# A change to a kernel

A Trainium2 kernel in Tile. Each change is traced through the code before it is run; then its result is given, and at the end why.

## The reference

~~~python
import jax, jax.numpy as jnp
from jax import lax
import numpy as np
D_MODEL = 2048
BATCH = 1
SEQ = 256
DEPTH = 1
CHUNK = 64
MEM_LEN = 256
D_MIX = D_MODEL
D_POOL = D_MIX // 2
POOL_WINDOWS = (2, 4, 8, 16)
N_POOL_GROUPS = len(POOL_WINDOWS)
POOL_GROUP = D_POOL // N_POOL_GROUPS
D_GLA = D_MIX - D_POOL
GLA_HEADS = 4
GLA_DV = D_GLA // GLA_HEADS
GLA_DK = GLA_DV // 2
D_GLA_K = GLA_HEADS * GLA_DK
GLA_GATE_RANK = 16
GLA_GATE_TEMP = 16.0
XATTN_HEADS = 4
XATTN_HEAD_DIM = D_MODEL // XATTN_HEADS
D_FF = ((8 * D_MODEL // 3 + 255) // 256) * 256
RMS_EPS = 1e-6
IN_SPLITS = (D_POOL,
             D_POOL + D_GLA_K,
             D_POOL + 2 * D_GLA_K,
             D_POOL + 2 * D_GLA_K + D_GLA,
             D_POOL + 2 * D_GLA_K + 2 * D_GLA)
IN_COLS = D_POOL + 2 * D_GLA_K + 2 * D_GLA + GLA_GATE_RANK
kernel_name = "hymba_pool_gla_macaron_memxattn"
def rms_norm(x, gain):
    xf = x.astype(jnp.float32)
    y = xf * lax.rsqrt(jnp.mean(xf * xf, axis=-1, keepdims=True) + RMS_EPS)
    return (y * gain.astype(jnp.float32)).astype(x.dtype)
def swiglu(h, w_gate, w_up, w_down):
    return (jax.nn.silu(h @ w_gate) * (h @ w_up)) @ w_down
def pool_mixer(u, pool_w, pool_scale):
    b, s, _ = u.shape
    uf = u.astype(jnp.float32).reshape(b, s, N_POOL_GROUPS, POOL_GROUP)
    cs = jnp.cumsum(uf, axis=1)
    count = jnp.arange(1, s + 1, dtype=jnp.float32)
    diffs = []
    for g, w in enumerate(POOL_WINDOWS):
        cs_g = cs[:, :, g]
        lagged = jnp.pad(cs_g, ((0, 0), (w, 0), (0, 0)))[:, :s]
        mean = (cs_g - lagged) / jnp.minimum(count, float(w))[None, :, None]
        diffs.append(mean - uf[:, :, g])
    d = jnp.stack(diffs, axis=2).astype(u.dtype)
    y = jnp.einsum('bsgc,gcd->bsgd', d, pool_w)
    return y.reshape(b, s, D_POOL) * pool_scale
def gla_mixer(q, k, v, g, a_lr, w_a2, b_a, head_norm):
    b, s, _ = q.shape
    nc = s // CHUNK
    dt = v.dtype
    log_a = jax.nn.log_sigmoid((a_lr @ w_a2 + b_a).astype(jnp.float32)) / GLA_GATE_TEMP
    def chunks(t, d):
        return t.astype(jnp.float32).reshape(b, nc, CHUNK, GLA_HEADS, d)
    qc = chunks(q, GLA_DK) * (GLA_DK ** -0.5)
    kc = chunks(k, GLA_DK)
    vc = chunks(v, GLA_DV)
    cum = jnp.cumsum(chunks(log_a, GLA_DK), axis=2)
    b_end = cum[:, :, -1:]
    k_dec = kc * jnp.exp(b_end - cum)
    q_dec = qc * jnp.exp(b_end)
    scores = jnp.einsum('bnihk,bnjhk->bnhij', qc, k_dec)
    o_intra = jnp.einsum('bnhij,bnjhv->bnihv', scores, vc)
    def step(state, xs):
        q_c, k_c, v_c, decay_c = xs
        o = jnp.einsum('bihk,bhkv->bihv', q_c, state)
        state = decay_c[..., None] * state + jnp.einsum('bjhk,bjhv->bhkv', k_c, v_c)
        return state, o
    xs = (jnp.moveaxis(q_dec, 1, 0), jnp.moveaxis(k_dec, 1, 0),
          jnp.moveaxis(vc, 1, 0), jnp.moveaxis(jnp.exp(b_end[:, :, 0]), 1, 0))
    s0 = jnp.zeros((b, GLA_HEADS, GLA_DK, GLA_DV), jnp.float32)
    _, o_inter = lax.scan(step, s0, xs)
    o = o_intra + jnp.moveaxis(o_inter, 0, 1)
    o = o * lax.rsqrt(jnp.mean(o * o, axis=-1, keepdims=True) + RMS_EPS)
    o = o.reshape(b, s, D_GLA) * head_norm.astype(jnp.float32)
    return o.astype(dt) * jax.nn.silu(g)
def mem_cross_attention(h, mem_h, w_q, w_kv, w_o):
    b, s, _ = h.shape
    q = (h @ w_q).reshape(b, s, XATTN_HEADS, XATTN_HEAD_DIM)
    kv = (mem_h @ w_kv).reshape(b, mem_h.shape[1], 2, XATTN_HEADS, XATTN_HEAD_DIM)
    k, v = kv[:, :, 0], kv[:, :, 1]
    logits = jnp.einsum('bshd,bmhd->bhsm', q, k).astype(jnp.float32) * (XATTN_HEAD_DIM ** -0.5)
    p = jax.nn.softmax(logits, axis=-1).astype(v.dtype)
    o = jnp.einsum('bhsm,bmhd->bshd', p, v).reshape(b, s, D_MODEL)
    return o @ w_o
def setup_inputs(seed: int = 0) -> dict:
    key = jax.random.key(seed)
    ks = jax.random.split(key, 32)
    def dense(k, shape, fan_in):
        return jax.random.normal(k, shape, jnp.float32) * (fan_in ** -0.5)
    def gain(k, shape):
        return 1.0 + 0.02 * jax.random.normal(k, shape, jnp.float32)
    L = DEPTH
    return {
        "x": jax.random.normal(ks[0], (BATCH, SEQ, D_MODEL), jnp.float32),
        "mem": jax.random.normal(ks[1], (BATCH, MEM_LEN, D_MODEL), jnp.float32),
        "ffn1_norm": gain(ks[2], (L, D_MODEL)),
        "ffn1_w_gate": dense(ks[3], (L, D_MODEL, D_FF), D_MODEL),
        "ffn1_w_up": dense(ks[4], (L, D_MODEL, D_FF), D_MODEL),
        "ffn1_w_down": dense(ks[5], (L, D_FF, D_MODEL), D_FF),
        "mix_norm": gain(ks[6], (L, D_MODEL)),
        "w_in": dense(ks[7], (L, D_MODEL, IN_COLS), D_MODEL),
        "pool_w": dense(ks[8], (L, N_POOL_GROUPS, POOL_GROUP, POOL_GROUP), POOL_GROUP),
        "pool_scale": 1.0 + 0.1 * jax.random.normal(ks[9], (L, D_POOL), jnp.float32),
        "gla_w_a2": dense(ks[10], (L, GLA_GATE_RANK, D_GLA_K), GLA_GATE_RANK),
        "gla_b_a": 0.1 * jax.random.normal(ks[11], (L, D_GLA_K), jnp.float32),
        "gla_head_norm": gain(ks[12], (L, D_GLA)),
        "w_out": dense(ks[13], (L, D_MIX, D_MODEL), D_MIX),
        "xattn_norm": gain(ks[14], (L, D_MODEL)),
        "mem_norm": gain(ks[15], (L, D_MODEL)),
        "xattn_w_q": dense(ks[16], (L, D_MODEL, D_MODEL), D_MODEL),
        "xattn_w_kv": dense(ks[17], (L, D_MODEL, 2 * D_MODEL), D_MODEL),
        "xattn_w_o": dense(ks[18], (L, D_MODEL, D_MODEL), D_MODEL),
        "ffn2_norm": gain(ks[19], (L, D_MODEL)),
        "ffn2_w_gate": dense(ks[20], (L, D_MODEL, D_FF), D_MODEL),
        "ffn2_w_up": dense(ks[21], (L, D_MODEL, D_FF), D_MODEL),
        "ffn2_w_down": dense(ks[22], (L, D_FF, D_MODEL), D_FF),
        "final_norm": gain(ks[23], (D_MODEL,)),
    }
def reference(x, mem, ffn1_norm, ffn1_w_gate, ffn1_w_up, ffn1_w_down, mix_norm, w_in,
              pool_w, pool_scale, gla_w_a2, gla_b_a, gla_head_norm, w_out,
              xattn_norm, mem_norm, xattn_w_q, xattn_w_kv, xattn_w_o,
              ffn2_norm, ffn2_w_gate, ffn2_w_up, ffn2_w_down, final_norm):
    for l in range(DEPTH):
        x = x + 0.5 * swiglu(rms_norm(x, ffn1_norm[l]), ffn1_w_gate[l], ffn1_w_up[l], ffn1_w_down[l])
        h = rms_norm(x, mix_norm[l])
        proj = h @ w_in[l]
        u, q, k, v, g, a_lr = jnp.split(proj, list(IN_SPLITS), axis=-1)
        y_pool = pool_mixer(u, pool_w[l], pool_scale[l])
        y_gla = gla_mixer(q, k, v, g, a_lr, gla_w_a2[l], gla_b_a[l], gla_head_norm[l])
        x = x + jnp.concatenate([y_pool, y_gla], axis=-1) @ w_out[l]
        x = x + mem_cross_attention(rms_norm(x, xattn_norm[l]), rms_norm(mem, mem_norm[l]),
                                    xattn_w_q[l], xattn_w_kv[l], xattn_w_o[l])
        x = x + 0.5 * swiglu(rms_norm(x, ffn2_norm[l]), ffn2_w_gate[l], ffn2_w_up[l], ffn2_w_down[l])
    return rms_norm(x, final_norm)
_drawn_inputs = setup_inputs
def setup_inputs(seed=0):
    import zlib
    import numpy as np
    out = dict(_drawn_inputs(seed))
    spreads = {}
    factors = {'ffn1_norm': 5.649,
     'mix_norm': 3.272,
     'gla_b_a': 3.692,
     'gla_head_norm': 8.0,
     'xattn_norm': 8.0,
     'mem_norm': 8.0,
     'ffn2_norm': 21.445,
     'final_norm': 8.263}
    for name, (base, spread) in spreads.items():
        noise = np.random.default_rng([zlib.crc32(name.encode()), seed]).standard_normal(out[name].shape)
        drawn = base * np.exp(spread * noise) if base else spread * noise
        out[name] = __import__('jax').numpy.asarray(drawn.astype(out[name].dtype))
    for name, factor in factors.items():
        out[name] = (out[name] * factor).astype(out[name].dtype)
    return out
~~~

## The kernel

This version passes the check below. Parts that the changes do not touch are left out, as marked.

~~~python
from contextlib import ExitStack
import concourse.bass as bass
import concourse.tile as tile
from concourse import mybir
from concourse.masks import make_identity
F32 = mybir.dt.float32
F32R = mybir.dt.float32r
AF = mybir.ActivationFunctionType
ALU = mybir.AluOpType
AX = mybir.AxisListType
PSUM = bass.MemoryType.PSUM
P = 128
D = 2048
S = 256
M = 256
FF = 5632
KT = D // P
NB = 512
CH = 64
H = 4
DK = 128
DV = 256
EPS = 1e-6
XHD = D // H
WINDOWS = (2, 4, 8, 16)
PAD = 16
G_FFN1, G_MIX, G_X, G_MEM, G_FFN2, G_PS, G_HN, G_BA, G_END = 0, 16, 32, 48, 64, 80, 88, 96, 100
class Stream:
    AHEAD = 2
    RAW = 3
    FIRST = 4
    def __init__(self):
        self.items = []
        self.units = []
        self.pending = []
    def _flush(self):
        due = [f for n, f in self.pending if n <= 0]
        self.pending = [(n, f) for n, f in self.pending if n > 0]
        self.items += [(None, f) for f in due]
    def op(self, f, after=0):
        self.pending.append((after, f))
        self._flush()
    def unit(self, load, f, split=None, prepare=None):
        self.items.append((len(self.units), f))
        self.units.append((load, split, prepare))
        self.pending = [(n - 1, h) for n, h in self.pending]
        self._flush()
# ... lines 48 to 61 left out
                def finish(done=done, rest=rest):
                    if rest:
                        rest()
                    if done + self.RAW < len(self.units):
                        load(done + self.RAW)
# ... lines 67 to 71 left out
def build(ctx, tc, I, out):
    nc = tc.nc
    st = Stream()
    head = ctx.enter_context(tc.tile_pool(name="head", bufs=1))
    main = ctx.enter_context(tc.tile_pool(name="main", bufs=1))
    wpool = ctx.enter_context(tc.tile_pool(name="wpool", bufs=1))
    const = ctx.enter_context(tc.tile_pool(name="const", bufs=1))
    tmp = ctx.enter_context(tc.tile_pool(name="tmp", bufs=1))
    psum = ctx.enter_context(tc.tile_pool(name="psum", bufs=4, space=PSUM))
    scope = {"stack": None}
    def open_scope(name):
        def f():
            scope["stack"] = ExitStack()
            scope["pool"] = scope["stack"].enter_context(
                tc.tile_pool(name=name, bufs=1, reuse_waits="tile")
            )
        return f
    def close_scope():
        scope["stack"].close()
        scope["stack"] = None
    def ptile(name):
        return psum.tile([P, 2, NB], F32, tag="ps", name=name)
    def four(ps):
        return ps.rearrange("p a (b c) -> p (a b) c", c=S)
    cnt = [0]
    def uid(s):
        cnt[0] += 1
        return f"{s}{cnt[0]}"
    def ctile():
        return scope["pool"].tile([P, 2, S], F32, tag="c", name=uid("c"), bufs=2)
    def ttile():
        return scope["pool"].tile([P, 2, S], F32, tag="t", name=uid("t"), bufs=3)
    LINE = 32
    def whole_lines(pool, shape, dt, tag, name, bufs=1):
        n = 1
        for s in shape[1:]:
            n *= s
        t = pool.tile([shape[0], -(-n // LINE) * LINE], dt, tag=tag, name=name, bufs=bufs)[:, :n]
        if len(shape) == 3:
            t = t.rearrange("p (a b) -> p a b", b=shape[2])
        elif len(shape) == 4:
            t = t.rearrange("p (a b c) -> p a b c", b=shape[2], c=shape[3])
        return t
    def ctl(name, shape):
        return whole_lines(const, shape, F32, name, name)
    ident = head.tile([P, P], F32, tag="ident", name="ident")
    make_identity(nc, ident)
    ones = const.tile([P, P], F32, tag="ones", name="ones")
# ... lines 120 to 129 left out
    dram = ctx.enter_context(tc.tile_pool(name="dram", bufs=1, space=bass.MemoryType.DRAM))
    X = [dram.tile([S, 2 * NB], F32, tag=f"X{b}", name=f"X{b}") for b in range(2)]
    xs = main.tile([P, KT, 2, S], F32R, tag="xs", name="xs")
    ys = main.tile([P, KT, 2, S], F32R, tag="ys", name="ys")
    def gcol(i):
        return gains[:, i : i + 1]
    def bc(r, n=2):
        return r.unsqueeze(1).to_broadcast([P, n, r.shape[1]])
    def f32(ap):
        return ap.bitcast(F32)
    def spare_transposes(n):
        ps = ptile(uid("pwarm"))
        for _ in range(n):
            nc.tensor.transpose(ps[:, 0, :P], ident, ident)
    def rsqrt(dst, sums, n, w):
        v, r = chain[:, 0, :w], chain[:, 1, :w]
        nc.vector.tensor_scalar(
# ... lines 147 to 154 left out
        else:
            nc.vector.tensor_tensor(out=v, in0=v, in1=dst, op=ALU.mult)
            nc.vector.tensor_tensor(out=v, in0=v, in1=r, op=ALU.add)
        nc.vector.reciprocal(out=dst, in_=v)
    def diagonal(col):
        d = scope["pool"].tile([P, P], F32, tag="diag", name=uid("diag"), bufs=4)
        nc.vector.tensor_scalar_mul(d, ident, col)
        return d
    def spread(ps, t, d):
        nc.tensor.matmul(ps[:, t * P : (t + 1) * P], ones, d, start=True, stop=True)
    def split_scaled(dst, kt, src, scale):
        hi = nc.scalar.activation(dst[:, kt, 0, :], src, AF.Copy, scale=scale)
        nc.vector.scalar_tensor_tensor(
            out=dst[:, kt, 1, :], in0=src, scalar=scale, in1=f32(dst[:, kt, 0, :]),
            op0=ALU.mult, op1=ALU.subtract,
        )
        return hi
    latest = {}
    def in_turn(engine, f):
        if engine in latest:
            with tc.issue_after(latest[engine].ins):
                latest[engine] = f()
        else:
            latest[engine] = f()
    def behind_weights(f):
        with tc.issue_after(latest["vector"].ins), tc.issue_after(latest["scalar"].ins):
            f()
    def split_weights(hi, lo, src):
        in_turn("scalar", lambda: nc.scalar.copy(hi, src))
        in_turn("vector", lambda: nc.vector.tensor_tensor(
            out=lo, in0=src, in1=f32(hi), op=ALU.subtract
        ))
    def split(hi, lo, src):
        nc.scalar.copy(hi, src)
        nc.vector.tensor_tensor(out=lo, in0=src, in1=f32(hi), op=ALU.subtract)
    def split_pair(dst, kt, src):
        split(dst[:, kt : kt + 2, 0, :], dst[:, kt : kt + 2, 1, :], src)
    def row_squares(src, c):
        for h in range(2):
            j = tmp.tile([P, S], F32, tag="j", name=uid("j"))
            nc.scalar.activation(j, src[h], AF.Square, accum_out=ss[:, h, c : c + 1])
    diag, rows = {}, {}
    def finish_norm(n, spread_too=True):
        nc.vector.tensor_reduce(out=sums, in_=ss[:, :, :n], axis=AX.X, op=ALU.add)
        rsqrt(Rcol, sums, D, 2)
        if spread_too:
            diag["R"] = [diagonal(Rcol[:, t : t + 1]) for t in range(2)]
    def spread_norm():
        ps = ptile(uid("ps"))
        for t in range(2):
            spread(ps[:, 0, :], t, diag["R"][t])
        R = rows["R"] = scope["pool"].tile([P, S], F32, tag="R", name=uid("R"))
        nc.vector.tensor_copy(R, ps[:, 0, :S])
    def joined(ps, dst, scale=None):
        c = ctile()
        nc.scalar.copy(c, ps[:, :, S:])
        nc.vector.tensor_tensor(out=dst, in0=ps[:, :, :S], in1=c, op=ALU.add)
        if scale is not None:
            nc.vector.tensor_tensor(out=dst, in0=dst, in1=bc(scale), op=ALU.mult)
    def block_a(srcs, act, evict, delays=(0, 1)):
        n_k = 4 * len(srcs)
        held = {}
        def unit(gi):
            def fn(wh, wl):
                if gi == 0:
                    held["ps"] = [ptile(uid("pa")) for _ in range(2)]
                wh, wl = (w.rearrange("p (k n) -> p k n", n=NB) for w in (wh, wl))
                for kk in range(4):
                    k = 4 * gi + kk
                    last = k == n_k - 1
                    a = act[:, k]
                    for n in range(4):
                        ps = held["ps"][n // 2][:, n % 2, :]
                        cols = slice(n * P, (n + 1) * P)
                        parts = [(ps, wh[:, kk, cols], a.rearrange("p a b -> p (a b)")),
                                 (ps[:, S:], wl[:, kk, cols], a[:, 0, :])]
                        if last:
                            parts.reverse()
                        for i, (o, w, x) in enumerate(parts):
                            nc.tensor.matmul(
                                o, w, x, start=k == 0 and i == 0, stop=last and i == 1
                            )
            return fn
        for gi, src in enumerate(srcs):
            st.unit(src, unit(gi))
        for p in range(2):
            st.op(lambda p=p: evict(p, held["ps"][p]), delays[p])
    def products(ps, act, k, h, wh, wl, first, last):
        tok = slice(h * P, (h + 1) * P)
        parts = [(act[:, k, 0, tok], wh), (act[:, k, 0, tok], wl), (act[:, k, 1, tok], wh)]
        for i, (a, w) in enumerate(parts):
            nc.tensor.matmul(ps, a, w, start=first and i == 0, stop=last and i == 2)
    def block_t(srcs, act, evict, delays=(0, 0)):
        n_k = 2 * len(srcs)
        held = {}
        def unit(gi):
            def fn(wh, wl):
                if gi == 0:
                    held["ps"] = [ptile(uid("pt")) for _ in range(2)]
                wh, wl = (w.rearrange("p (k j n) -> p k j n", j=2, n=NB) for w in (wh, wl))
                for j in range(2):
                    for kk in range(2):
                        k = 2 * gi + kk
                        for h in range(2):
                            products(held["ps"][j][:, h, :], act, k, h, wh[:, kk, j], wl[:, kk, j],
                                     k == 0, k == n_k - 1)
            return fn
# ... lines 262 to 265 left out
    def jtile():
        return tmp.tile([P, NB], F32, tag="j", name=uid("j"))
    class Sums:
        def __init__(self, name, act, pairs, over):
            self.name, self.act, self.pairs, self.over = name, act, pairs, over
        def make(self, g):
            act, i = self.act, self.pairs.index(g)
            n = 3 if self.over else 4
            if i == 0:
                self.tile = scope["pool"].tile(
                    [P, len(self.pairs), 2, n, P], F32R, tag=self.name, name=uid(self.name)
                )
            a, k = jtile(), slice(2 * g, 2 * g + 2)
            nc.vector.tensor_tensor(
                out=a.rearrange("p (k s) -> p k s", k=2), in0=f32(act[:, k, 0, :]),
                in1=f32(act[:, k, 1, :]), op=ALU.add,
            )
            a = a.rearrange("p (n s) -> p n s", n=4)
# ... lines 284 to 288 left out
            )
            nc.vector.tensor_tensor(out=p12, in0=p12, in1=p22, op=ALU.add)
            split(self.tile[:, i, 0], self.tile[:, i, 1], a[:, 4 - n :])
            if self.over:
                split(act[:, 2 * g, 0, P:], act[:, 2 * g, 1, P:], p11)
        def parts(self, g):
            i, n = self.pairs.index(g), 3 if self.over else 4
            t = [[self.tile[:, i, p, m] for p in range(2)] for m in range(n)]
            return [[self.act[:, 2 * g, p, P:] for p in range(2)]] + t if self.over else t
    def add_weights(u, raw):
        t = scope["pool"].tile([P, 4 * NB], F32, tag="T", name=f"T{u}")
        w = raw.rearrange("p (b n) -> p b n", n=NB)
        v = t.rearrange("p (b n) -> p b n", n=NB)
        nc.vector.tensor_tensor(
            out=v[:, 0:2], in0=w[:, 1:3], in1=w[:, 0:1].to_broadcast([P, 2, NB]), op=ALU.add
        )
        nc.vector.tensor_tensor(out=v[:, 2], in0=v[:, 0], in1=w[:, 2], op=ALU.add)
        nc.vector.tensor_tensor(out=v[:, 3], in0=v[:, 2], in1=w[:, 3], op=ALU.add)
        return t
    def split_seven(u, raw, t):
        th, tl = (
            wpool.tile([P, 4 * NB], F32R, tag=n, name=f"{n}{u}", bufs=st.AHEAD + 1)
            for n in ("wh", "wl")
        )
        r = [
            scope["pool"].tile([P, 3 * NB], F32R, tag=n, name=f"{n}{u}", bufs=2)
            for n in ("xh", "xl")
        ]
        split_weights(*r, raw[:, NB:])
        split_weights(th, tl, t)
        parts = [x.rearrange("p (b n) -> p b n", n=NB) for x in (th, tl, *r)]
        return [parts], None
    def seven(banks, act, sums, g, fresh, ends, weights):
        th, tl, rh, rl = weights
        k0, k1, lo, hi = 2 * g, 2 * g + 1, slice(0, P), slice(P, S)
        a11, a12, a22 = ([act[:, k, p, t] for p in range(2)] for k, t in ((k0, lo), (k1, lo), (k1, hi)))
        s3, n1, n4, s2 = sums.parts(g)
        table = {
# ... lines 327 to 330 left out
        }
        order = ("P1", "P7", "P5", "P6", "P2", "P3", "P4") if "P1" in fresh else (
            "P1", "P2", "P3", "P7", "P5", "P6", "P4")
        for n in order:
            (a, b), wh, wl = table[n]
            for j, (x, w) in enumerate(((a, wh), (a, wl), (b, wh))):
                nc.tensor.matmul(
                    banks[n], x, w, start=n in fresh and j == 0, stop=n in ends and j == 2
                )
    def block_s(srcs, act, sums, order, evict, merge=None, sevens=None):
        sevens = [g for g in order if g in (sevens or sums.pairs)]
        held, seen = {"banks": {}}, set()
        def banks(*names):
            t = ptile(uid("pt"))
            for i, n in enumerate(names):
                held["banks"][n] = t[:, i]
            return t
        def open_whole():
            if "ps" not in held:
                c = banks("P2", "P4")
                held["ps"] = (banks("P3", "P0"), c)
        def open_parts():
            held["parts"] = (banks("P1", "P6"), banks("P7", "P5"))
        names = {(1, 0): "P2", (1, 1): "P4", (0, 0): "P3", (0, 1): "P0"}
        def unit_s(g):
            def fn(weights):
                if g == sevens[0]:
                    open_parts()
                open_whole()
                fresh = {f"P{i}" for i in range(1, 8)} - seen
                seen.update(fresh)
                ends = ("P1", "P5", "P6", "P7") if g == sevens[-1] else ()
                seven(held["banks"], act, sums, g, fresh, ends, weights)
            return fn
# ... lines 365 to 377 left out
        def combine():
            e = held["e"] = scope["pool"].tile([P, 4, NB], F32, tag="sg", name=uid("sg"), bufs=2)
            a, b = held["parts"]
            nc.scalar.copy(e[:, 0], a[:, 0])
            nc.vector.tensor_tensor(out=e[:, 3], in0=a[:, 1], in1=e[:, 0], op=ALU.add)
            nc.vector.tensor_tensor(
                out=e[:, 1:3], in0=b, in1=e[:, 3:4].to_broadcast([P, 2, NB]), op=ALU.add
            )
            nc.vector.tensor_tensor(out=e[:, 3], in0=b[:, 1], in1=e[:, 1], op=ALU.add)
            if merge is not None:
                merge(e[:, 2:4], e[:, 0:2])
        def join(j):
            if merge is not None:
                evict(j, held["ps"][j])
                return
            e = held["e"][:, 0:2] if j else held["e"][:, 2:4]
            nc.vector.tensor_tensor(
                out=e, in0=held["ps"][j], in1=e, op=ALU.add if j else ALU.subtract
            )
            evict(j, e)
        for g in order:
            if g in sevens:
                st.unit(srcs[g], unit_s(g), split_seven, add_weights)
                if g == sevens[-1]:
                    st.op(combine)
            else:
                st.unit(srcs[g], unit_p(g))
        for j in (1, 0):
            st.op(lambda j=j: join(j))
    def block_b(srcs, act, evict, delay=0):
        n_k = 4 * len(srcs)
        held = {}
        def unit(gi):
            def fn(wh, wl):
                if gi == 0:
                    held["ps"] = ptile(uid("pb"))
                wh, wl = (w.rearrange("p (k n) -> p k n", n=NB) for w in (wh, wl))
                for kk in range(4):
                    k = 4 * gi + kk
                    for h in range(2):
                        products(held["ps"][:, h, :], act, k, h, wh[:, kk], wl[:, kk],
                                 k == 0, k == n_k - 1)
            return fn
        for gi, src in enumerate(srcs):
            st.unit(src, unit(gi))
        st.op(lambda: evict(held["ps"]), delay)
    def wload(dst, w, k0, n, n0, cols=NB):
        nc.sync.dma_start(
            dst, w[k0 * P : (k0 + n) * P, n0 : n0 + cols].rearrange("(k p) n -> p k n", p=P)
        )
    def wblock(w, n0, k0=0, nk=KT):
        def src(k):
            return lambda raw: wload(raw.rearrange("p (k n) -> p k n", n=NB), w, k, 4, n0)
        return [src(k0 + k) for k in range(0, nk, 4)]
    loaded = []
    def wwide(w, n0, k0=0, nk=KT):
        def src(k):
            def load(raw):
                raw = raw.rearrange("p (k n) -> p k n", n=2 * NB)
                if len(loaded) < 3:
                    for kk in range(2):
                        parts = (0, NB) if not loaded else (0,)
                        for c in parts:
                            n = 2 * NB // len(parts)
                            wload(raw[:, kk : kk + 1, c : c + n], w, k + kk, 1, n0 + c, n)
                            next(first_loads, None)
                else:
                    wload(raw, w, k, 2, n0, 2 * NB)
                loaded.append(1)
            return load
        return [src(k0 + k) for k in range(0, nk, 2)]
    def wtwo(wa, wb, n0, k0=0, nk=KT):
        def src(k):
            def load(raw):
                raw = raw.rearrange("p (k j n) -> p k j n", j=2, n=NB)
                for j, w in enumerate((wa, wb)):
                    wload(raw[:, :, j, :], w, k, 2, n0)
            return load
        return [src(k0 + k) for k in range(0, nk, 2)]
    def gain_columns(names, queue):
        t = rows["gain"] = scope["pool"].tile([P, P], F32, tag="gain", name=uid("gain"), bufs=2)
        if len(names) > 1:
            nc.vector.memset(t, 0.0)
        for name, at, n in names:
            queue.dma_start(t[at : at + n, :], I[name].rearrange("o (k p) -> (o k) p", p=P))
    def turn_gains(lo, hi):
        ps = ptile(uid("pgain"))
        n = hi if lo == 0 else P
        nc.tensor.transpose(ps[:, 0, :n], rows["gain"][:n, :], ident[:n, :n])
        copied = nc.vector.tensor_copy(gains[:, lo:hi], ps[:, 0, lo:hi])
        if lo == 0:
            latest["vector"] = copied
    xrows = {}
    def x_tile(b):
        xrows[b] = scope["pool"].tile([P, 2, 2 * NB], F32, tag="sg", name=uid("x"), bufs=2)
        return xrows[b]
    def load_x(c):
        b = c // 4
        if c % 4 == 0:
            x_tile(b)
        at = (c % 4) * S
        nc.sync.dma_start(
            xrows[b][:, :, at : at + S],
            I["x"][0].rearrange("(h p) d -> p h d", p=P)[:, :, c * S : (c + 1) * S],
        )
    def first_load_order():
        for c in range(1, 8):
            load_x(c)
            yield
    first_loads = first_load_order()
    def x_cols(c, n):
        b = c // (2 * NB)
        return xrows[b][:, :, c - b * 2 * NB : c - b * 2 * NB + n]
    def x_chunk(c):
        v = ptile(uid("px"))[:, 0, :].rearrange("p (a b) -> p a b", a=2)
        k = 2 * c
        for j in range(2):
            for h in range(2):
                nc.tensor.transpose(
                    v[:, j, h * P : (h + 1) * P], x_cols((k + j) * P, P)[:, h], ident
                )
        for j in range(2):
            rows["hi", c] = split_scaled(xs, k + j, v[:, j, :], gcol(G_FFN1 + k + j))
    def x_squares(c):
        with tc.issue_after(rows["hi", c].ins):
            row_squares([x_cols(c * S, S)[:, h] for h in range(2)], c)
    def more_gains():
        gain_columns(
            [("mix_norm", G_MIX, 16), ("xattn_norm", G_X, 16), ("mem_norm", G_MEM, 16),
             ("ffn2_norm", G_FFN2, 16), ("pool_scale", G_PS, 8), ("gla_head_norm", G_HN, 8),
             ("gla_b_a", G_BA, 4)], nc.sync,
        )
    def fetch_x(b, src=None):
        t = x_tile(b)
        for h in range(2):
            rows_h = slice(h * P, (h + 1) * P)
            nc.sync.dma_start(
                t[:, h], X[b][rows_h, :] if src is None else src[rows_h, b * 2 * NB : (b + 1) * 2 * NB]
            )
    def store_x(b):
        for h in range(2):
            nc.sync.dma_start(X[b][h * P : (h + 1) * P, :], xrows[b][:, h])
    def residual(scale, b, last=1):
        def evict(j, ps):
            x = x_cols((2 * b + j) * NB, NB)
            nc.vector.scalar_tensor_tensor(
                out=x, in0=ps, scalar=scale, in1=x, op0=ALU.mult, op1=ALU.add
            )
            if j == last:
                store_x(b)
        return evict
    def early_parts(scale, b):
        def merge(minus, plus):
            for j, e, s in ((1, plus, scale), (0, minus, -scale)):
                x = x_cols((2 * b + j) * NB, NB)
                nc.vector.scalar_tensor_tensor(
                    out=x, in0=e, scalar=s, in1=x, op0=ALU.mult, op1=ALU.add
                )
        return merge
    def fold(c, gain):
# ... lines 538 to 546 left out
        for h in range(2):
            q = tmp.tile([P, NB], F32, tag="j", name=uid("j"))
            nc.scalar.activation(q, x[:, h], AF.Square, accum_out=ss[:, h, c : c + 1])
    def into_x(w, act, scale, gain=None, k0=0, nk=KT, spread_too=True, src=None,
               sums=None):
        for b in range(2):
# ... lines 553 to 566 left out
    FF_PARTS = ((0, 4), (4, 4), (8, 3))
    PAIRS, Y_PAIRS = (0, 2, 4), (0, 4)
    Y_ORDER = ((1, 2, 3, 4, 0, 5, 6, 7), (1, 2, 0, 3, 4, 5, 6, 7))
    Y_SEVEN = ((0,), (0, 4))
    CLEAR = PAIRS[-1] + 2
    def ffn(wg, wu, wd, down):
        gate = {}
        x_sums = Sums("xe", xs, PAIRS, False)
        y_sums = Sums("ye", ys, Y_PAIRS, True)
        def hidden():
            e = scope["pool"].tile([P, 4, NB], F32, tag="sg", name=uid("sg"), bufs=2)
            return {0: e[:, 2:4], 1: e[:, 0:2]}
        def ev_gate(j, c, fresh):
            if fresh and fresh == 1 + j:
                gate["new"] = hidden()
            g = gate["new"][j] if fresh else c
            gate[j] = g
            for h in range(2):
                nc.scalar.activation(g[:, h, :], c[:, h, :], AF.Silu, scale=Rcol[:, h : h + 1])
        def late_up(held, j, c):
            behind_weights(lambda: ev_up(j, c, held))
        def ev_up(j, c, held=gate):
            g = held[j]
            for h in range(2):
                nc.vector.scalar_tensor_tensor(
                    out=g[:, h, :], in0=c[:, h, :], scalar=Rcol[:, h : h + 1], in1=g[:, h, :],
                    op0=ALU.mult, op1=ALU.mult,
                )
        def turn(g, k):
            v = four(ptile(uid("ph")))
            for i in range(4):
                for h in range(2):
                    nc.tensor.transpose(
                        v[:, i, h * P : (h + 1) * P], g[:, h, i * P : (i + 1) * P], ident
                    )
            split(ys[:, k : k + 4, 0, :], ys[:, k : k + 4, 1, :], v)
        for i, g in enumerate(PAIRS):
            st.op(lambda g=g: x_sums.make(g), 5 + i)
        for lo, n in FF_PARTS:
            whole = n == KT // 4
            for b in range(0, n - 1, 2):
                n0 = (lo + b) * NB
                if lo == b == 0:
                    block_t(wwide(wg, n0), xs, lambda j, ps: ev_gate(j, ps, 1))
                else:
                    block_s(wwide(wg, n0), xs, x_sums, range(8), lambda j, c: ev_gate(j, c, 0))
                held, up = {}, {}
                into_down = whole and b
                block_s(wwide(wu, n0), xs, x_sums, range(8), up.__setitem__)
                st.op(lambda held=held: held.update(gate))
                for j in (1, 0):
                    st.op(lambda j=j, held=held, up=up: late_up(held, j, up[j]),
                          0 if into_down else 2)
                wait = CLEAR if b + 2 < n - 1 else 1 if into_down else 4
                for j in range(2):
                    st.op(lambda j=j, b=b, held=held: turn(held[j], 4 * (b + j)), wait)
            if n % 2:
                def both(j, ps):
                    if j:
                        ev_up(0, ps)
                    else:
                        ev_gate(j, ps, 1)
                block_t(wtwo(wg, wu, (lo + n - 1) * NB), xs, both)
                st.op(lambda n=n: turn(gate[0], 4 * (n - 1)), 1)
            if whole:
                for g, after in zip(Y_PAIRS, (2, 4)):
                    st.op(lambda g=g: behind_weights(lambda: y_sums.make(g)), after)
            down(wd, 4 * lo, 4 * n, lo + n == FF // NB, y_sums if whole else None)
    st.op(lambda: spare_transposes(12))
    st.op(lambda: turn_gains(0, G_MIX))
    st.op(lambda: x_chunk(0))
    for c in range(1, 8):
        st.op(lambda c=c: x_chunk(c), c - 1 if c < 3 else c - 2)
    for c in range(8):
        st.op(lambda c=c: x_squares(c), 6)
    st.op(lambda: finish_norm(8, False), 7)
    st.op(more_gains, 8)
    st.op(lambda: turn_gains(G_MIX, G_END), 22)
    def down_first(wd, k0, nk, last, sums):
        into_x(wd, ys, 0.5, G_MIX if last else None, k0, nk, src=None if k0 else I["x"][0],
               sums=sums)
    ffn(I["ffn1_w_gate"][0], I["ffn1_w_up"][0], I["ffn1_w_down"][0], down_first)
    st.op(close_scope, 1)
    st.op(open_scope("s_mix"), 1)
    w_in = I["w_in"][0]
    mix = {}
    def mt(name, shape, tag=None, bufs=1):
        t = whole_lines(scope["pool"], shape, F32, tag or name, uid(name), bufs)
        mix[name] = t
        return t
    def mixer_constants():
        keep = mt("keep", [P, S])
        nc.gpsimd.memset(keep, 1.0)
        for c in range(S // CH):
            nc.gpsimd.memset(keep[:, c * CH : c * CH + 1], 0.0)
        wa2 = mt("wa2", [32, H * DK])
        for i in range(2):
            nc.sync.dma_start(wa2[16 * i : 16 * i + 16, :], I["gla_w_a2"][0])
    st.op(mixer_constants, 2)
    def m4():
        return scope["pool"].tile([P, 2 * 2 * (S + PAD)], F32, tag="m4", name=uid("m4"), bufs=3)
    def as_pad(t):
        return t[:, : 2 * (S + PAD)].rearrange("p (a b) -> p a b", a=2)
    def as_four(t):
        return t[:, : 4 * S].rearrange("p (a b) -> p a b", a=4)
    def ev_pool(b):
        def evict(p, ps):
            g = 2 * b + p
            w = WINDOWS[g]
            u, s0, s1 = (as_pad(m4()) for _ in range(3))
            L = S + PAD
            nc.gpsimd.memset(u[:, :, :PAD], 0.0)
            joined(ps, u[:, :, PAD:], rows["R"])
            src, dst, other, n = u, s0, s1, 1
            while n < w:
                lo = 2 * n - 1
                nc.vector.tensor_tensor(
                    out=dst[:, :, lo:L], in0=src[:, :, lo:L], in1=src[:, :, lo - n : L - n], op=ALU.add
                )
                src, dst, other, n = dst, other, dst, 2 * n
            nc.vector.scalar_tensor_tensor(
                out=src[:, :, PAD : PAD + w - 1], in0=src[:, :, PAD : PAD + w - 1], scalar=float(w),
                in1=bc(invc[:, : w - 1]), op0=ALU.mult, op1=ALU.mult,
            )
            nc.vector.scalar_tensor_tensor(
                out=src[:, :, PAD:], in0=src[:, :, PAD:], scalar=1.0 / w, in1=u[:, :, PAD:],
                op0=ALU.mult, op1=ALU.subtract,
            )
            split_pair(ys, 8 + 2 * g, src[:, :, PAD:])
        return evict
    def load_pool(raw):
        nc.sync.dma_start(
            raw.rearrange("p (g t d) -> p g t d", g=4, t=2),
            I["pool_w"][0].rearrange("g (t p) d -> p g t d", p=P),
        )
# ... lines 702 to 715 left out
    def pool_out(g):
        for dt in range(2):
            split_scaled(ys, 2 * g + dt, mix["pp", g][:, dt, :], gcol(G_PS + 2 * g + dt))
    def load_a(raw):
        nc.sync.dma_start(
            raw[:, : KT * 16].rearrange("p (k c) -> p k c", c=16),
            w_in[:, 8 * NB :].rearrange("(k p) c -> p k c", p=P),
        )
    def split_a(w, raw):
        src = raw[:, : KT * 16].rearrange("p (k c) -> p k c", c=16)
        v = w.rearrange("p (k c) -> p k c", c=P)
        nc.vector.tensor_scalar_mul(v, bc(ident, KT), 0.0)
        split(v[:, :, 0:16], v[:, :, 16:32], src)
    def a_unit(w):
        ps = mix["pa"] = ptile(uid("pa"))
        w = w.rearrange("p (k c) -> p k c", c=P)
        for k in range(KT):
            nc.tensor.matmul(
                ps[:, 0, :], w[:, k, :], xs[:, k].rearrange("p a b -> p (a b)"),
                start=k == 0, stop=k == KT - 1,
            )
    def ev_a():
        ps = mix["pa"]
        c = ctile()
        t = mt("aT", [32, S])
        nc.scalar.copy(c[:32, 0, :], ps[:32, 0, S:])
        nc.vector.tensor_tensor(out=t, in0=ps[:32, 0, :S], in1=c[:32, 0, :], op=ALU.add)
        nc.vector.tensor_tensor(out=t, in0=t, in1=rows["R"][:32, :], op=ALU.mult)
    def decay():
# ... lines 745 to 753 left out
        nc.scalar.activation(e, e, AF.Exp, scale=-1.0)
# ... lines 755 to 764 left out
        E = mt("E", [P, 4 * 4])
# ... lines 766 to 771 left out
        nc.scalar.activation(e, e, AF.Exp, scale=1.0 / 16)
        nc.gpsimd.tensor_tensor(out=e, in0=e, in1=bc(rows["R"], H), op=ALU.mult)
        mix["e"] = e
        Ev = E.rearrange("p (h c) -> p h c", c=4)
        F = mt("F", [P, 3, 4])
# ... lines 777 to 779 left out
    def ev_q(p, ps):
        if p == 0:
            mt("q", [P, H, S])
        q = mix["q"][:, 2 * p : 2 * p + 2, :]
        joined(ps, q)
        nc.vector.scalar_tensor_tensor(
            out=q, in0=q, scalar=DK ** -0.5, in1=bc(rows["R"]), op0=ALU.mult, op1=ALU.mult
        )
    def ev_k(p, ps):
        if p == 0:
            mt("k", [P, H, S])
        k = mix["k"][:, 2 * p : 2 * p + 2, :]
        joined(ps, k)
        nc.vector.tensor_tensor(out=k, in0=k, in1=mix["e"][:, 2 * p : 2 * p + 2, :], op=ALU.mult)
# ... lines 794 to 802 left out
        st.op(lambda g=g: pool_out(g))
    def ev_v(b):
        def evict(ps):
            if b == 0:
                mt("v", [P, 2, 2 * NB])
                s = mt("ST", [P, 2, S])
                nc.gpsimd.memset(s[64:128, 0, 0:CH], 0.0)
                nc.gpsimd.memset(s[64:128, 1, 2 * CH : 3 * CH], 0.0)
            for h in range(2):
                nc.scalar.activation(
                    mix["v"][:, h, b * NB : (b + 1) * NB], ps[:, h, :], AF.Copy, scale=Rcol[:, h : h + 1]
                )
        return evict
    def scores(h):
        q, kd, E, F = mix["q"][:, h, :], mix["k"][:, h, :], mix["E"], mix["F"]
        e = lambda c: E[:, 4 * h + c : 4 * h + c + 1]
        f = lambda i: F[:, i, h : h + 1]
        QD = m4()
        at = (0, 3 * CH, 5 * CH)
        factors = {(0, 1): e(1), (0, 2): f(0), (0, 3): f(2), (1, 2): e(2), (1, 3): f(1), (2, 3): e(3)}
        for j in range(3):
            nc.scalar.copy(QD[:, at[j] + j * CH : at[j] + (j + 1) * CH], q[:, j * CH : (j + 1) * CH])
            for c in range(j + 1, 4):
                nc.vector.tensor_scalar_mul(
                    QD[:, at[j] + c * CH : at[j] + (c + 1) * CH], q[:, c * CH : (c + 1) * CH],
                    factors[j, c],
                )
        ps = ptile(uid("pq"))
        for j in range(4):
            part = slice((j % 2) * CH, (j % 2 + 1) * CH)
            rhs = QD[:, at[j] + j * CH : at[j] + S] if j < 3 else q[:, 3 * CH :]
            nc.tensor.matmul(
                ps[part, j // 2, j * CH : S], kd[:, j * CH : (j + 1) * CH], rhs, start=True, stop=True
            )
        s = mix["ST"]
        for j in range(4):
            part = slice((j % 2) * CH, (j % 2 + 1) * CH)
            nc.vector.tensor_copy(s[part, j // 2, j * CH :], ps[part, j // 2, j * CH : S])
    def attend(h):
        s, v = mix["ST"], mix["v"]
        po = ptile(uid("po"))
        for vt in range(2):
            col = h * DV + vt * P
            nc.tensor.matmul(
                po[:, vt, :S], v[:, 0, col : col + P], s[:, 0, :], start=True, stop=False
            )
            nc.tensor.matmul(
                po[:, vt, 2 * CH : S], v[:, 1, col : col + P], s[:, 1, 2 * CH :], start=False, stop=True
            )
        if h % 2 == 0:
            mix["oz", h // 2] = as_four(m4())
        q = mix["osq", h] = ttile()
        nc.scalar.activation(q, po[:, :, :S], AF.Square)
        i = h % 2
        nc.vector.tensor_copy(mix["oz", h // 2][:, 2 * i : 2 * i + 2, :], po[:, :, :S])
    def head_squares(h):
        sq = mix["osq", h]
        nc.vector.tensor_tensor(out=sq[:, 0, :], in0=sq[:, 0, :], in1=sq[:, 1, :], op=ALU.add)
    def head_norms(b):
        pn = ptile(uid("pn"))
        for i in range(2):
            sq = mix["osq", 2 * b + i]
            for t in range(2):
                nc.tensor.matmul(
                    pn[:, 0, 2 * i + t : 2 * i + t + 1], sq[:, 0, t * P : (t + 1) * P],
                    ones[:, 0:1], start=True, stop=True,
                )
        r = mt("r", [P, 4])
        rsqrt(r, pn[:, 0, :4], DV, 4)
        mix["diag"] = [diagonal(r[:, i : i + 1]) for i in range(4)]
    def head_scale(b):
        ps = ptile(uid("ps"))
        for i in range(4):
            spread(ps[:, i // 2, :], i % 2, mix["diag"][i])
        for i in range(2):
            oz = mix["oz", b][:, 2 * i : 2 * i + 2, :]
            nc.vector.tensor_tensor(out=oz, in0=oz, in1=bc(ps[:, i, :S]), op=ALU.mult)
    def ev_g(b):
        def evict(p, ps):
            h = 2 * b + p
            t = ttile()
            joined(ps, t, rows["R"])
            nc.scalar.activation(t, t, AF.Silu)
            for vt in range(2):
                nc.vector.scalar_tensor_tensor(
                    out=t[:, vt, :], in0=mix["oz", b][:, 2 * p + vt, :], scalar=gcol(G_HN + 2 * h + vt),
                    in1=t[:, vt, :], op0=ALU.mult, op1=ALU.mult,
                )
            split_pair(ys, 8 + 2 * h, t)
        return evict
    for b in range(2):
        block_b(wblock(w_in, (4 + b) * NB), xs, ev_v(b))
        for i in range(2):
            h = 2 * b + i
            at = 1 + i - b
            st.op(lambda h=h: scores(h), at)
            st.op(lambda h=h: attend(h), at + 1)
            st.op(lambda h=h: head_squares(h), at + 1)
        st.op(lambda b=b: head_norms(b), 4)
        st.op(lambda b=b: head_scale(b), 5)
    block_a(wblock(w_in, 6 * NB), xs, ev_g(0))
    block_a(wblock(w_in, 7 * NB), xs, ev_g(1))
    st.op(close_scope, 1)
    st.op(open_scope("s_x"), 1)
    xa = {}
    def xt(name, shape, dt=F32, tag=None, bufs=1):
        t = whole_lines(scope["pool"], shape, dt, tag or name, uid(name), bufs)
        xa[name] = t
        return t
    def mem_in():
        for h in range(2):
            t = xt(f"mem{h}", [P, D], tag="kv", bufs=2)
            nc.sync.dma_start(t, I["mem"][0, h * P : (h + 1) * P, :])
    def mem_norm():
        for c in range(8):
            row_squares([xa[f"mem{h}"][:, c * S : (c + 1) * S] for h in range(2)], c)
        nc.vector.tensor_reduce(out=sums, in_=ss, axis=AX.X, op=ALU.add)
        rsqrt(Rm, sums, D, 2)
        for h in range(2):
            nc.vector.tensor_scalar_mul(xa[f"mem{h}"], xa[f"mem{h}"], Rm[:, h : h + 1])
    def mem_fold(c):
        v = four(ptile(uid("tm")))
        for j in range(4):
            for h in range(2):
                nc.tensor.transpose(
                    v[:, j, h * P : (h + 1) * P],
                    xa[f"mem{h}"][:, c * NB + j * P : c * NB + (j + 1) * P], ident,
                )
        for j in range(4):
            split_scaled(xs, 4 * c + j, v[:, j, :], gcol(G_MEM + 4 * c + j))
    st.op(mem_in, 2)
    st.op(mem_norm, 6)
    into_x(I["w_out"][0], ys, 1.0, G_X)
    w_q, w_kv, w_o = I["xattn_w_q"][0], I["xattn_w_kv"][0], I["xattn_w_o"][0]
    def ev_Q(h):
        def evict(p, ps):
            t = ttile()
            joined(ps, t, rows["R"])
            split_pair(ys, 4 * h + 2 * p, t)
        return evict
    def ev_K(p, ps):
        if p == 0:
            xt("K", [P, 4, 2, M], F32R, tag="kv", bufs=2)
        t = ttile()
        joined(ps, t)
        split_pair(xa["K"], 2 * p, t)
    def ev_V(ps):
        V = xt("V", [P, 2, 2, XHD], F32R, tag="kv", bufs=2)
        split(V[:, :, 0, :], V[:, :, 1, :], ps)
    def logits(h):
        ps = ptile(uid("pl"))
# ... lines 954 to 961 left out
        scale = XHD ** -0.5
# ... lines 963 to 974 left out
    def probs(h):
        ps = ptile(uid("pt"))
        for mtile in range(2):
            for t in range(2):
                nc.tensor.transpose(
                    ps[:, mtile, t * P : (t + 1) * P], xa["P"][:, t, mtile * P : (mtile + 1) * P], ident
                )
        PT = xt("PT", [P, 2, 2, S], F32R)
        split(PT[:, :, 0, :], PT[:, :, 1, :], ps[:, :, :S])
# ... lines 984 to 1002 left out
        st.op(lambda h=h: logits(h), 2)
        st.op(lambda h=h: probs(h), 3)
        block_b(wblock(w_kv, D + h * NB), xs, ev_V)
        st.op(lambda h=h: values(h), 1)
# ... lines 1007 to 1010 left out
    def last_gain():
        fin["gB"] = scope["pool"].tile([P, D], F32, tag="T", name="gB")
        nc.sync.dma_start(fin["gB"], I["final_norm"].partition_broadcast(P))
    def down_last(wd, k0, nk, last, sums):
        if last:
            down_end(wd, k0, nk)
        else:
            into_x(wd, ys, 0.5, None, k0, nk, sums=sums)
    def down_end(wd, k0, nk):
# ... lines 1020 to 1033 left out
        def unit(b, k):
            def fn(wh, wl):
                for h in range(2):
                    mm(b, k, h, wh, wl)
            return fn
        def end_unit(b):
            def fn(wh, wl):
                kept.append((wh, wl))
                mm(b, nk - 2, 0, wh, wl)
            return fn
        def update(nb, h):
            if h == 0:
                t = scope["pool"].tile([P, 3 * NB], F32, tag=("xh", "xl")[nb % 2], name=uid("O"), bufs=2)
                fin[nb] = t[:, : 2 * NB].rearrange("p (h n) -> p h n", h=2)
            xn = x_cols(nb * NB, NB)[:, h]
            return nc.vector.scalar_tensor_tensor(
                out=xn, in0=acc_ps[nb][:, h, :], scalar=0.5, in1=xn, op0=ALU.mult, op1=ALU.add
            )
        def square(nb, h):
            return nc.scalar.activation(
                fin[nb][:, h], x_cols(nb * NB, NB)[:, h], AF.Square, accum_out=ss[:, h, nb : nb + 1]
            )
        def weigh(nb, h):
            nc.gpsimd.tensor_tensor(
                out=fin[nb][:, h], in0=x_cols(nb * NB, NB)[:, h],
                in1=fin["gB"][:, nb * NB : (nb + 1) * NB], op=ALU.mult,
            )
        def in_order(ins):
            return tc.keep_in_program_order(ins)
        def row_factor(h, between=None):
            t, r = sums[:, h : h + 1], Rcol[:, h : h + 1]
            v, q = chain[:, 0, h : h + 1], chain[:, 1, h : h + 1]
# ... lines 1066 to 1076 left out
            in_order(nc.vector.reciprocal(out=r, in_=v))
        def finish(engine, h, c, lo=0, hi=NB, queue=nc.sync):
            at = slice(c * NB + lo, c * NB + hi)
            x, r = fin[c][:, h, lo:hi], Rcol[:, h : h + 1]
# ... lines 1081 to 1115 left out
        def ready_sqrt():
            tc.keep_in_program_order(nc.scalar.activation(sums, Rcol, AF.Sqrt))
# ... lines 1118 to 1130 left out
    def prepare(u, f):
        if f:
            summed[u] = f(u, raws[u])
    def load(u):
        raws[u] = wpool.tile([P, 4 * NB], F32, tag="raw", name=f"raw{u}", bufs=st.RAW)
        st.units[u][0](raws[u])
    def split_unit(u, own):
        raw = raws.pop(u)
        if own is split_seven:
            return split_seven(u, raw, summed.pop(u))
        parts = [
            wpool.tile([P, 4 * NB], F32R, tag=t, name=f"{t}{u}", bufs=st.AHEAD + 1)
            for t in (("wh",) if own else ("wh", "wl"))
        ]
        if own:
            own(parts[0], raw)
            return parts, None
        hi, lo = parts
        step = {0: NB, 1: 2 * NB, 2: 2 * NB}.get(u, 4 * NB)
        for c in range(0, 4 * NB, step):
            part = slice(c, c + step)
            split_weights(hi[:, part], lo[:, part], raw[:, part])
        return (hi, lo), None
    open_scope("s_ffn1")()
    load_x(0)
    gain_columns([("ffn1_norm", G_FFN1, 16)], nc.scalar)
    for u in range(st.RAW):
        load(u)
    st.emit(load, prepare, split_unit)
_INS = ['x', 'mem', 'ffn1_norm', 'ffn1_w_gate', 'ffn1_w_up', 'ffn1_w_down', 'mix_norm', 'w_in',
        'pool_w', 'pool_scale', 'gla_w_a2', 'gla_b_a', 'gla_head_norm', 'w_out', 'xattn_norm',
        'mem_norm', 'xattn_w_q', 'xattn_w_kv', 'xattn_w_o', 'ffn2_norm', 'ffn2_w_gate',
        'ffn2_w_up', 'ffn2_w_down', 'final_norm']
_OUT = (1, S, D)
def program(shapes):
    import concourse.bacc as _bacc
    nc = _bacc.Bacc("TRN2", target_bir_lowering=False, num_devices=1)
    args = {
        name: nc.dram_tensor(f"in_{name}", shapes[name], F32, kind="ExternalInput").ap()
        for name in _INS
    }
    out = nc.dram_tensor("out", _OUT, F32, kind="ExternalOutput").ap()
    with tile.TileContext(nc, schedule_with_timeline_sim=True) as tc, ExitStack() as ctx:
        build(ctx, tc, args, out)
    return nc
def kernel(**inputs):
    import numpy as _np
    from concourse.bass_utils import run_bass_kernel_spmd as _run
    arrays = {f"in_{name}": _np.ascontiguousarray(inputs[name]) for name in _INS}
    nc = program({name: arrays[f"in_{name}"].shape for name in _INS})
    r = _run(nc, [arrays], core_ids=[0])
    return r.results[0]["out"]
~~~

## The check

Each version is built for the chip and then run in the instruction-level simulator with its race detector on. The run must end, and the outputs must be finite and agree with the reference within bounds. A version can fail by a data race, a semaphore race, a deadlock, NaN or inf, wrong values, a read of memory that it has not written, or a refusal by the build. The simulator fills memory that was never written with NaN and refuses most reads of bytes that still belong to an earlier tile. Tile gives a tile its slot at its first write; tiles of one tag take their slots in the order in which the code first writes them, while other ready work may be reordered; a deadlock over slots is found when the kernel is built.

## Change 1, to the kernel above

~~~diff
--- before.py
+++ after.py
@@ -205,10 +205,12 @@
             spread(ps[:, 0, :], t, diag["R"][t])
         R = rows["R"] = scope["pool"].tile([P, S], F32, tag="R", name=uid("R"))
         nc.vector.tensor_copy(R, ps[:, 0, :S])
-    def joined(ps, dst, scale=None):
+    def joined(ps, dst, scale=None, first=False):
         c = ctile()
         nc.scalar.copy(c, ps[:, :, S:])
-        nc.vector.tensor_tensor(out=dst, in0=ps[:, :, :S], in1=c, op=ALU.add)
+        add = nc.vector.tensor_tensor(out=dst, in0=ps[:, :, :S], in1=c, op=ALU.add)
+        if first:
+            latest["vector"] = add
         if scale is not None:
             nc.vector.tensor_tensor(out=dst, in0=dst, in1=bc(scale), op=ALU.mult)
     def block_a(srcs, act, evict, delays=(0, 1)):
@@ -299,11 +301,12 @@
         t = scope["pool"].tile([P, 4 * NB], F32, tag="T", name=f"T{u}")
         w = raw.rearrange("p (b n) -> p b n", n=NB)
         v = t.rearrange("p (b n) -> p b n", n=NB)
-        nc.vector.tensor_tensor(
-            out=v[:, 0:2], in0=w[:, 1:3], in1=w[:, 0:1].to_broadcast([P, 2, NB]), op=ALU.add
-        )
-        nc.vector.tensor_tensor(out=v[:, 2], in0=v[:, 0], in1=w[:, 2], op=ALU.add)
-        nc.vector.tensor_tensor(out=v[:, 3], in0=v[:, 2], in1=w[:, 3], op=ALU.add)
+        for o, a, b in (
+            (v[:, 0:2], w[:, 1:3], w[:, 0:1].to_broadcast([P, 2, NB])),
+            (v[:, 2], v[:, 0], w[:, 2]),
+            (v[:, 3], v[:, 2], w[:, 3]),
+        ):
+            in_turn("vector", lambda: nc.vector.tensor_tensor(out=o, in0=a, in1=b, op=ALU.add))
         return t
     def split_seven(u, raw, t):
         th, tl = (
@@ -440,7 +443,10 @@
                         for c in parts:
                             n = 2 * NB // len(parts)
                             wload(raw[:, kk : kk + 1, c : c + n], w, k + kk, 1, n0 + c, n)
-                            next(first_loads, None)
+                            if c or loaded:
+                                next(first_loads, None)
+                    if len(loaded) == 2:
+                        next(first_loads, None)
                 else:
                     wload(raw, w, k, 2, n0, 2 * NB)
                 loaded.append(1)
@@ -616,7 +622,7 @@
                 st.op(lambda held=held: held.update(gate))
                 for j in (1, 0):
                     st.op(lambda j=j, held=held, up=up: late_up(held, j, up[j]),
-                          0 if into_down else 2)
+                          0 if into_down else 3 if b + 2 < n - 1 else 2)
                 wait = CLEAR if b + 2 < n - 1 else 1 if into_down else 4
                 for j in range(2):
                     st.op(lambda j=j, b=b, held=held: turn(held[j], 4 * (b + j)), wait)
@@ -881,7 +887,7 @@
         def evict(p, ps):
             h = 2 * b + p
             t = ttile()
-            joined(ps, t, rows["R"])
+            joined(ps, t, rows["R"], b == 0)
             nc.scalar.activation(t, t, AF.Silu)
             for vt in range(2):
                 nc.vector.scalar_tensor_tensor(
@@ -898,9 +904,9 @@
             st.op(lambda h=h: scores(h), at)
             st.op(lambda h=h: attend(h), at + 1)
             st.op(lambda h=h: head_squares(h), at + 1)
-        st.op(lambda b=b: head_norms(b), 4)
-        st.op(lambda b=b: head_scale(b), 5)
-    block_a(wblock(w_in, 6 * NB), xs, ev_g(0))
+        st.op(lambda b=b: head_norms(b), 5 - 2 * b)
+        st.op(lambda b=b: head_scale(b), 6 - b)
+    block_a(wblock(w_in, 6 * NB), xs, ev_g(0), (0, 0))
     block_a(wblock(w_in, 7 * NB), xs, ev_g(1))
     st.op(close_scope, 1)
     st.op(open_scope("s_x"), 1)
@@ -1149,6 +1155,8 @@
         step = {0: NB, 1: 2 * NB, 2: 2 * NB}.get(u, 4 * NB)
         for c in range(0, 4 * NB, step):
             part = slice(c, c + step)
+            if u == 0 and c == step:
+                latest["scalar"] = rows["hi", 0]
             split_weights(hi[:, part], lo[:, part], raw[:, part])
         return (hi, lo), None
     open_scope("s_ffn1")()
~~~

### Trace

1. Hunks in order.
   - `joined` gains `first`. When set, its add is stored as `latest["vector"]`. Memory touched is unchanged: PSUM `ps`, tag "c", `dst`.
   - `add_weights`: the three vector adds into tag "T" now run through `in_turn`. Operands are unchanged.
   - `wwide`: the interleave of `first_loads` with the first three weight loads changes (tag "sg" x tiles).
   - `late_up`: delay 3 instead of 2 when `b + 2 < n - 1`.
   - `ev_g`: passes `b == 0` as `first`.
   - `head_norms` delay 4,4 becomes 5,3. `head_scale` delay 5,5 becomes 6,5. First gate block delays (0,1) become (0,0). Tags "t", "diag", "r", "m4" and PSUM "ps" are involved.
   - `split_unit`: at `u == 0 and c == step`, `latest["scalar"] = rows["hi", 0]`.

2. `joined`. Is `add` usable as an anchor? `in_turn` already stores the return of `nc.vector.tensor_tensor` and reads `.ins`, so the type fits. The add still depends on the scalar copy and the `ps` matmuls. Later weight splits queue behind it. It needs earlier-traced matmuls, whose weights were split earlier, plus slots of "c" (2) and "t" (3). No later-traced split feeds it, provided the "t" slots are free; step 8 tests that.

3. `add_weights`. Does the lambda in the loop capture the last `o, a, b`? `in_turn` calls `f()` in both branches before the next trip, so trip 1 writes v[0:2], trip 2 v[2], trip 3 v[3]. v[3] reads v[2] and w[3], as before. Shapes: [P,2,512] from w[1:3] plus a broadcast of w[0:1], then two [P,512]. The old data dependencies remain.

4. Can the new ordering close a slot cycle? "T" has one slot, and `split_weights(th, tl, t)` reads it. If T(u+2) were added, in trace order, before split(u), then the add would wait for split(u), and split(u), now in turn, would wait for the add. The emit loop is partly left out. The printed facts: sevens in the hidden-layer blocks are units 0, 2, 4, then 8; in the down orders g=0 is at position 4, or g=0,4 at positions 2,4. They are never adjacent. `prepare` reads `raws[u]`, and `load(done + self.RAW)` creates raw u only when unit u-3 finishes. With `AHEAD` 2 and three slots of "wh", the names point to unit u-2 being split by then. A split of u-1 placed behind the adds of u is harmless: raw u takes the slot of raw u-3, not u-1's. No cycle appears in printed lines, but the exact order is in the omitted ones.

5. `wwide` count. `load_x(0)` runs directly; the generator owes c=1..7. Old calls: 4+2+2 = 8, the last returning None. New, unit 0: `loaded` empty, c=0 skipped and c=512 taken, twice: 2 calls. Unit 1: `loaded` length 1, two calls. Unit 2: two calls, plus the extra one from `len(loaded) == 2`. Total 7, so c=7 is loaded exactly. All three loads precede `st.emit`, so every x chunk read in `x_chunk` has its DMA traced first. `x_tile(1)` comes at c=4, within unit 1's loads; "sg" holds both x tiles. Closed.

6. `late_up`. Only n=4, b=0 satisfies 0+2<3; n=3 gives 2<2, false. Does `up[j]` hold PSUM? In `join` without `merge`, `evict(j, e)` hands over the SBUF "sg" half, so no bank is held. The "sg" pool has two slots, gate e1 and up e2. The next gate block's `combine` takes a third tile after its unit 4, i.e. 5 units on. Up is last read at 3 units, so e2's slot is freed by something traced earlier. `turn` comes at CLEAR = 4+2 = 6, after `late_up`. `held` is a copy made at delay 0, and `gate` changes only after 8 units.
   `behind_weights` puts ev_up behind the latest split, which may need "xh" (2 slots) or "wh" (3 slots) freed by units 0 to 2 of the next block. Those units wait for PSUM freed by `combine` and `join` of the up block, traced earlier. They do not wait for ev_up. No cycle.

7. Head schedule, counting units of the gate block after `block_b(1)`. Ops queued after `block_b(0)` have used 4 counts by then. After unit 1: `head_norms(0)`, then (queued later) `attend(2)`, `head_squares(2)`, `scores(3)`. After unit 2: `head_scale(0)`, `attend(3)`, `head_squares(3)`. After unit 3: `head_norms(1)`. After unit 4: both `ev_g(0)`. After unit 5: `head_scale(1)`. `mix["diag"]` is written by norms(0), read by scale(0), rewritten by norms(1), read by scale(1): never clobbered. "diag" has four slots, four per batch, released in between. "r" has one slot; its first tile's readers are traced before its second write. `ev_g(0)` needs `oz[0]` scaled: done at unit 2. `ev_g(1)` comes after unit 8, scale(1) at 5. `head_norms(1)` needs squares(3): unit 2 before unit 3.

8. "t" slots: osq0, osq1, osq2 fill three. osq3 comes at unit 2 and needs osq0 or osq1 released by norms(0), traced at unit 1. `ev_g(0)` takes two at unit 4, and norms(1) at 3 has read osq2 and osq3. Fine. "m4": oz0, oz1 and one QD, in the same order as before.

9. PSUM: four two-bank tiles. The gate block holds two from unit 1 to 4; the other two serve pn, po, pq and ps in turn, each emptied by vector or scalar reads traced next. With (0,0), both accumulators are read before the next block's pair is first written, less pressure than before. In `head_norms`, start=True matmuls clear bits in one bank, but each column is a single matmul; the Trainium skill's PSUM page says clearing touches bits, not data. Earlier columns keep their values.

10. `split_unit`. Does `rows["hi", 0]` exist at u=0? It is set in `x_chunk(0)`, an op with delay 0 flushed before unit 0. Ops before the first unit: spare transposes, `turn_gains(0, G_MIX)`, `x_chunk(0)`, `x_chunk(1)` (delay 0): four, the value of `FIRST`. `turn_gains` also sets `latest["vector"]` for weight splits to follow, which suggests that those ops precede the splits. The use of `FIRST` is omitted, so this stays the main doubt: otherwise a KeyError. The condition holds once, at c=512. The activation depends on x, gains and transposes, none on weights. Replacing the anchor drops only a scalar issue preference; the hi copies keep their own data dependencies.

11. Weighing. No printed line yields a race, stale read or wrong index. The riskiest new access is the lookup of `rows["hi", 0]`, closed by `st.op(lambda: x_chunk(0))` ahead of the first unit. Second is the T ordering, limited by the raw loads and the spacing of the sevens. The forecast is a pass.

Verdict before the run: it passes the check (chance of passing: 84 in 100).

### Result

The version passed the check.

## Why change 1 passed

A near version produced NaN or inf:

~~~text
NonfiniteError: px15_387 has 32768 nan elements, 100%
~~~

From that version to this one:

~~~diff
--- before.py
+++ after.py
@@ -446,4 +446,6 @@
                             if c or loaded:
                                 next(first_loads, None)
+                    if len(loaded) == 2:
+                        next(first_loads, None)
                 else:
                     wload(raw, w, k, 2, n0, 2 * NB)
~~~

The place where it could most easily have broken is the loading of x. `load_x(0)` runs directly, and `first_load_order` owes seven more, c = 1 to 7, each advanced only by a call to `next(first_loads, None)`. The guard `if c or loaded:` drops the two c = 0 calls of unit 0, so the first three weight loads make 2 + 2 + 2 = 6 calls. The added lines under `len(loaded) == 2` make the seventh. The old code made 4 + 2 + 2 = 8, one of them spare.

The near version lacks those two lines. There `load_x(7)` is never traced, because later weight loads take the `else` branch, and columns 768 to 1023 of the second x tile stay unwritten. `x_chunk(7)` transposes them, and `split_scaled` then reads `v[:, j, :]`, which is 128 × 256 = 32768 elements. The message names exactly that many, all NaN. Numbering the `uid` names through the first units gives `px15` to chunk 7, on the likely order that chunks 0 and 1 precede unit 0.

The rule comes from the code and the stated check: every chunk read needs its own load, and memory never written holds NaN. On a chip the near version would compute with whatever those bytes held (not run).

The trace in hindsight. Step 5 decided it: it recounted the calls as 8 before and 7 after and found c=7 loaded exactly. Step 11 named the `rows["hi", 0]` lookup as the riskiest place, though the near version broke at the load count. Steps 4 and 10 rested on the left-out emit loop, with `FIRST` and `AHEAD` read partly from their names. The pass settles both doubts for this build: no KeyError arose, and no slot cycle came from the ordered "T" adds. It also bears out the slot and delay reasoning of steps 6 to 9 in the simulator.

To carry over. When a change guards or moves calls that advance a generator of loads, count the calls over all trips against the items it must yield, since `next(..., None)` hides a surplus, and a shortfall raises nothing at the calls.
